# A change to a kernel

A Trainium2 kernel in raw Bass. Each change is traced through the code before it is run; then its result is given, and at the end why.

## The inputs

From the reference program:

~~~python
D_MODEL = 2048
BATCH = 1
SEQ = 512
DEPTH = 2
EPS = 1e-6
GLA_HEADS = 4
GLA_DK = D_MODEL // 16
GLA_DV = D_MODEL // 8
GLA_LOWRANK = 16
GLA_TAU = 16.0
GLA_CHUNK = 64
FOX_HEADS = 8
FOX_DH = D_MODEL // 16
FOX_W = FOX_HEADS * FOX_DH
FOX_BLOCK = 128
S5_WIDTH = D_MODEL
S5_GROUP_CH = 16
S5_GROUPS = S5_WIDTH // S5_GROUP_CH
S5_STATE = 64
N_EVEN = (DEPTH + 1) // 2
N_ODD = DEPTH // 2
AB_SIZES = (GLA_HEADS * GLA_DK, GLA_HEADS * GLA_DK, GLA_HEADS * GLA_DV, GLA_LOWRANK, GLA_HEADS * GLA_DV,
            FOX_W, FOX_W, FOX_W, FOX_HEADS, FOX_W)
AB_IN = sum(AB_SIZES)
MIX_W = GLA_HEADS * GLA_DV + FOX_W
NORM_EPS = 1e-6
BLOCK = 128
LRU_WIDTH = 1024
LRU_BLOCKS = 8
LRU_BLOCK_DIM = LRU_WIDTH // LRU_BLOCKS
CONV_WIDTH = 4
LRU_C = 8.0
SWA_Q_HEADS = 16
SWA_KV_HEADS = 2
SWA_HEAD_DIM = 64
SWA_GROUP = SWA_Q_HEADS // SWA_KV_HEADS
SWA_WIDTH = SWA_Q_HEADS * SWA_HEAD_DIM
SWA_KV_WIDTH = SWA_KV_HEADS * SWA_HEAD_DIM
WINDOW = 128
EVEN_IN = sum(EVEN_SPLITS)
MLA_V = 128
def setup_inputs(seed=0):
    out = dict(first_inputs(seed))
    for name, value in second_inputs(seed + 1).items():
        if name != "x":
            out[name + "_2"] = value
    return out
def setup_inputs(seed=0):
    import zlib
    import numpy as np
    out = dict(_drawn_inputs(seed))
    spreads = {}
    factors = {'ab_norm_g': 5.398,
     'gla_alpha_b': 8.0,
     'gla_head_g': 8.0,
     'fox_f_b': 4.986,
     'c_norm_g': 8.0,
     's5_lambda_re': 64.0,
     's5_lambda_im': 35.216,
     's5_log_step': 36.8,
     's5_b_re': 49.52,
     's5_b_im': 49.832,
     's5_c_re': 49.848,
     's5_c_im': 49.424,
     'glu_b': 8.0,
     'final_norm_g': 4.814,
     'l0_gate_x_b_2': 24.819,
     'l0_gate_a_b_2': 38.659,
     'l0_sinks_2': 8.0,
     'l1_q_norm_2': 8.0,
     'l1_kv_norm_2': 8.0,
     'l1_lambda_q1_2': 8.0,
     'l1_lambda_q2_2': 3.821,
     'l1_subln_2': 29.61}
    for name, (base, spread) in spreads.items():
        noise = np.random.default_rng([zlib.crc32(name.encode()), seed]).standard_normal(out[name].shape)
        drawn = base * np.exp(spread * noise) if base else spread * noise
        out[name] = __import__('jax').numpy.asarray(drawn.astype(out[name].dtype))
    for name, factor in factors.items():
        out[name] = (out[name] * factor).astype(out[name].dtype)
    return out
~~~

## The kernel

This version passes the check below. Parts that the changes do not touch are left out, as marked.

~~~python
from contextlib import ExitStack
import concourse.bass as bass
from concourse import mybir
F32 = mybir.dt.float32
F32R = mybir.dt.float32r
I32 = mybir.dt.int32
ALU = mybir.AluOpType
ACT = mybir.ActivationFunctionType
AX = mybir.AxisListType
P = 128
L = 512
NTOK = L // P
D = 2048
KT = D // P
BLK = 512
MT = BLK // P
PK = 2
RING = 4
AHEAD = 3
EPS = 1e-6
NEG = -1e30
LOWEST = -3e38
GH, GDK, GDV, GRANK, GTAU = 4, 128, 256, 16, 16.0
FH, FD = 8, 128
SG, SC, SP_, ST = 128, 16, 64, 8
SK = L // ST
SPAIR = 8
SSL = SG // (2 * SPAIR)
RB, CW, LRU_C = 8, 4, 8.0
WH, WD, WKV = 16, 64, 2
MH, MNOPE, MROPE, MQR, MKVR = 8, 128, 64, 768, 512
DH, DQK = 8, 64
LAMBDA_INIT = 0.8 - 0.6 * 2.718281828459045 ** -0.3
# ... lines 34 to 40 stand in the diff
ZT_ROWS = 20608
ZN = dict(v=0, fv=1024, u=2048, wv=4096, dv=4224, mv=5248)
ZN_COLS = 6272
class Region:
    def __init__(self, w, kts, c0, blocks, width, form, evac, dst=None, d0=0, arg=None):
        self.w, self.kts, self.c0, self.blocks, self.width = w, kts, c0, blocks, width
# ... lines 47 to 52 stand in the diff
    def cols(self):
        return L if self.form == "T" else self.width
class Attention:
    def __init__(self, *, buf, tiles, heads, comps, dv, scale, key_tiles, products, bias, bias_ready, pool_work, value,
                 kt0, loads, values, units0, jobs0, tiles0, in0, mix, first_wait, sink=None, lam=None, gain=None):
        self.buf, self.tiles, self.heads, self.comps, self.dv, self.scale = buf, tiles, heads, comps, dv, scale
        self.key_tiles, self.products, self.bias, self.bias_ready = key_tiles, products, bias, bias_ready
        self.pool_work, self.value, self.kt0 = pool_work, value, kt0
        self.mix, self.loads, self.values, self.first_wait, self.sink, self.lam, self.gain = mix, loads, values, first_wait, sink, lam, gain
        self.units0, self.jobs0, self.tiles0, self.in0 = units0, jobs0, tiles0, in0
        self.per = heads * NTOK
        self.jobs = tiles * self.per
        self.units = self.jobs * comps
        self.steps = self.jobs + 4
def count_regions(regions):
    piece, bank, stage = 0, [0] * MT, [0] * MT
    for r in regions:
        r.piece0, r.bank0, r.stage0 = piece, list(bank), list(stage)
        piece += r.blocks * r.pieces
        for m in range(r.banks):
            bank[m] += r.blocks
            if r.dst is not None:
                stage[m] += r.blocks
    return piece
VECTORS = dict(
    ab_norm_g=("ab_norm_g", 0, D), c_norm_g=("c_norm_g", 0, D), final_norm_g=("final_norm_g", None, D),
    norm_a=("norm_gains_2", 0, D), norm_b=("norm_gains_2", 1, D), last_g=("final_norm_gain_2", None, D),
    alpha_b=("gla_alpha_b", 0, GH * GDK), head_g=("gla_head_g", 0, GH * GDV), glu_b=("glu_b", 0, D),
    kv_norm=("l1_kv_norm_2", None, MKVR),
    conv_b=("l0_conv_b_2", None, RB * P), lam=("l0_lru_lambda_2", None, RB * P),
    q_norm=("l1_q_norm_2", None, MQR), subln=("l1_subln_2", None, P),
    gx_b=("l0_gate_x_b_2", None, RB * P), ga_b=("l0_gate_a_b_2", None, RB * P),
    conv_w=("l0_conv_w_2", None, CW * RB * P), f_b=("fox_f_b", None, FH))
COL, NROWS = {}, 0
for _name, (_, _, _n) in VECTORS.items():
# ... lines 88 to 91 left out
NCOLS = NROWS + WH
def build(nc, inp, out):
    ctx = ExitStack()
    def sem(name):
        return ctx.enter_context(nc.semaphore(name))
    def dram(name, shape):
        return nc.dram_tensor(name, shape, F32, kind="Internal").ap()
    def sb(name, shape, dtype=F32):
        return ctx.enter_context(nc.sbuf_tensor(name, [P] + shape, dtype))
    def overlay(base, tensors):
        made = {}
        with ExitStack() as scope:
            if base:
                scope.enter_context(nc.sbuf_tensor(f"gap_{base}_{tensors[0][0]}", [P, base // 4], F32))
# ... lines 106 to 112 left out
    negc_dram = dram("negc_dram", (FH, L))
    raw = sb("raw", [RING, PK * BLK])
    whi = sb("whi", [RING, PK * BLK], F32R)
    wlo = sb("wlo", [RING, PK * BLK], F32R)
# ... lines 117 to 119 left out
    cols = sb("cols", [NCOLS])
# ... lines 121 to 125 left out
    rows = sb("rows", [2, P])
# ... lines 127 to 133 left out
    A = overlay(0, [("a_hi", [KT, L], F32R), ("a_lo", [KT, L], F32R)])
    B = overlay(HALF, [("b_hi", [KT, L], F32R), ("b_lo", [KT, L], F32R)])
# ... lines 136 to 138 left out
    AB_HI_LO = {"A": (A["a_hi"], A["a_lo"]), "B": (B["b_hi"], B["b_lo"])}
    X_OF = {"A": (XA["xa"], XA["xa_in"], XA["xa_sq"], XA["xa_n"]),
            "B": (XB["xb"], XB["xb_in"], XB["xb_sq"], XB["xb_n"])}
    pg = [ctx.enter_context(nc.psum_tensor(f"pg{m}", [P, L], F32)) for m in range(MT)]
# ... lines 143 to 145 left out
    raw_in = [sem(f"raw_in{s}") for s in range(RING)]
    hi_ready, lo_ready, w_used = sem("w_hi_ready"), sem("w_lo_ready"), sem("w_used")
# ... lines 148 to 151 left out
    sq_ready, acc_done = sem("squares_ready"), sem("squares_added")
    x_stored = sem("x_stored")
    rs_ready, sd_ready, rstd_ready = sem("square_sum_ready"), sem("deviation_ready"), sem("rstd_ready")
    xn_ready, nh_ready, h_ready = sem("normed_ready"), sem("normed_hi_ready"), sem("normed_lo_ready")
    act_seq, dve_seq = sem("act_seq"), sem("dve_seq")
    glu_in = [sem(f"glu_operands_in{n}") for n in range(2)]
    glu_mid, glu_done, glu_hi, glu_lo = sem("glu_gates"), sem("glu_products"), sem("glu_hi"), sem("glu_lo")
    counts = {}
    def col(name, n=0):
        return cols[:, COL[name] + n:COL[name] + n + 1]
    def serial(eng, s):
        def run(ins):
            counts[s.name] = counts.get(s.name, 0) + 1
            ins.then_inc(s, 1)
            eng.wait_ge(s, counts[s.name])
        return run
    barriers = {}
    def barrier(eng, who):
        barriers[who] = barriers.get(who, 0) + 1
        eng.drain().then_inc(bar, 1)
        eng.wait_ge(bar, 4 * barriers[who])
    def window(w):
        return lambda i, q, c0: w[q * PK * P:(q + 1) * PK * P, bass.ds(c0 + i * BLK, BLK)].rearrange(
            "(k p) n -> p k n", p=P)
    def to_zt(name, row=0):
        return lambda i, m, r: zt[bass.ds(ZT[name] + row + i * BLK + m * P, r.rows(m)), :]
    def to_zn(name):
        return lambda i, m, r: zn[m * P:(m + 1) * P, bass.ds(ZN[name] + i * BLK, r.width)]
    def T(w, c0, n, evac, dst):
        made = []
        if n // BLK:
            made.append(Region(window(w), KT, c0, n // BLK, BLK, "T", evac, to_zt(dst)))
        if n % BLK:
# ... lines 185 to 190 stand in the diff
        return [Region(window(w), KT, 0, D // BLK, BLK, "T", "resid")]
    def as3(name):
        return inp[name][0]
    wab, wc = as3("ab_w_in"), as3("c_w_in")
    w0, w1 = inp["l0_w_in_2"], inp["l1_w_in_2"]
    uq = inp["l1_w_uq_2"].rearrange("(k p) (h c) -> p k h c", p=P, h=MH)
    ukv = inp["l1_w_ukv_2"].rearrange("(k p) (h c) -> p k h c", p=P, h=MH)
# ... lines 198 to 204 stand in the diff
        ("B", resid(as3("ab_w_out"))),
        ("B", N(wc, 0, D, "u") + T(wc, D, D, "silu", "sgate")),
        ("A", [Region(window(as3("glu_w")), KT, 0, D // BLK, BLK, "T", "glu")]),
        ("B", resid(as3("c_w_out"))),
        ("B", T(w0, L0["x"], 1024, "copy", "rx")),
        ("B", T(w0, L0["q"], 1024, "copy", "wq") + T(w0, L0["k"], 128, "copy", "wkv") + N(w0, L0["v"], 128, "wv")),
        ("B", T(w0, L0["gate"], 1024, "silu", "rgate") + T(w0, L0["sgate"], 1024, "silu", "wgate")),
        ("A", resid(inp["l0_w_out_2"])),
        ("A", [Region(window(w1), KT, L1["cq"], 1, BLK, "T", "keep", None, 0, 0),
               Region(window(w1), KT, L1["cq"] + BLK, 1, MQR - BLK, "T", "keep", None, 0, 4),
               Region(window(w1), KT, L1["ckv"], 1, BLK, "T", "keep", None, 0, 6)]
         + T(w1, L1["kr"], MROPE, "copy", "kr")),
        ("A", T(w1, L1["dq"], 1024, "copy", "dq")),
        ("LQ", [Region(heads_of(uq, 4, 0, MNOPE), MQR // P, 0, 2, BLK, "T", "copy", to_zt("qn")),
                Region(heads_of(uq, 8, MNOPE, MROPE), MQR // P, 0, 1, BLK, "T", "copy", to_zt("qr"))]),
        ("LK", [Region(heads_of(ukv, 4, 0, MNOPE), MKVR // P, 0, 2, BLK, "T", "copy", to_zt("kn")),
                Region(heads_of(ukv, 4, MNOPE, P), MKVR // P, 0, 2, BLK, "N", "copy", to_zn("mv"))]),
        ("A", T(w1, L1["dk"], 1024, "copy", "dk") + N(w1, L1["dv"], 1024, "dv")),
        ("A", T(w1, L1["gate"], 1024, "silu", "mgate") + T(w1, L1["dgate"], 1024, "silu", "dgate")),
        ("B", resid(inp["l1_w_out_2"])),
    ]
    (GLA_IN, FOX_IN, AB_GATES, AB_OUT, C_IN, C_GLU, C_OUT, LRU_IN, SWA_IN, L0_GATES, L0_OUT, LATENT_IN, DIFF_Q, MLA_Q, MLA_KV,
     DIFF_KV, L1_GATES, L1_OUT) = range(len(PHASES))
    pieces_in_all = count_regions([r for _, rs in PHASES for r in rs])
    landed, at_slot = [], [0] * RING
    for _, rs in PHASES:
        for r in rs:
            if r.kts != KT:
                r.dmas = PK
            for n in range(r.piece0, r.piece0 + r.blocks * r.pieces):
                at_slot[n % RING] += 16 * r.dmas
                landed.append(at_slot[n % RING])
    def pieces_before(n):
        return PHASES[n][1][0].piece0
    def stores_by(n, m):
        return 16 * sum(r.blocks for _, rs in PHASES[:n + 1] for r in rs if m < r.banks and r.dst is not None)
    def wait_stored(eng, n):
        for m in range(MT):
            eng.wait_ge(stored[m], stores_by(n, m))
    def sp_loads(sp, r):
        for i in range(r.blocks):
            for q in range(r.pieces):
                n = r.piece0 + q + i * r.pieces
                slot = n % RING
                if r.evac == "glu" and i == 0 and q == AHEAD + RING:
                    s5_sp(sp)
# ... lines 251 to 273 stand in the diff
        else:
            eng.wait_ge(bank_ready[m], r.ready0[m] + 1 + i)
    ready = [0] * MT
    for _, rs in PHASES:
        for r in rs:
            r.ready0 = list(ready)
            for m in range(r.banks - 1):
                ready[m] += r.blocks
    def act_piece(act, r, i, q, extra):
        split_hi(act, r.piece0 + i * r.pieces + q + AHEAD)
        if q < r.pieces - 1:
            return
        if r.evac in ("copy", "silu"):
            for m in range(r.banks):
                bank_full(act, r, i, m)
                if r.stage0[m] + i > 0:
                    act.wait_ge(stored[m], 16 * r.stage0[m] + 16 * i)
                nc.scalar.activation(stage[:r.rows(m), m, :r.cols()], pg[m][:r.rows(m), :r.cols()],
                                     ACT.Copy if r.evac == "copy" else ACT.Silu).then_inc(evacd[m], 1)
        elif r.evac == "resid":
            x, _, sq, _ = X_OF["B" if extra["src"] == "A" else "A"]
            for m in range(r.banks):
                act.wait_ge(evacd[m], r.bank0[m] + 1 + i)
                if m >= 2 or i:
                    act.wait_ge(acc_done, extra["acc0"] + m - 1 + i * MT)
                nc.scalar.activation(sq[:, m % 2, :], x[:, i * MT + m, :], ACT.Square).then_inc(sq_ready, 1)
        elif r.evac == "glu":
            for m in range(r.banks):
                bank_full(act, r, i, m)
                if i:
                    act.wait_ge(glu_mid, MT * (i - 1) + m + 1)
                nc.scalar.activation(stage[:, m, :], pg[m][:, :], ACT.Sigmoid,
                                     bias=col("glu_b", MT * i + m)).then_inc(evacd[m], 1)
            for m in range(r.banks):
                n = MT * i + m
                act.wait_ge(glu_done, n + 1)
                nc.scalar.activation(B["b_hi"][:, n, :], G["glu_z"][:, n % 2, :], ACT.Copy).then_inc(glu_hi, 1)
    def dve_piece(dve, r, i, q, extra):
        split_lo(dve, r.piece0 + i * r.pieces + q + AHEAD)
        if q < r.pieces - 1:
            return
        if r.evac == "resid":
            x, xin, _, _ = X_OF["B" if extra["src"] == "A" else "A"]
            for m in range(r.banks):
                bank_full(dve, r, i, m)
                dve.wait_ge(xin_in[m], 16 * (extra["xin0"] + 1) + 16 * i)
                nc.vector.tensor_tensor(x[:, i * MT + m, :], xin[:, m, :], pg[m][:, :], ALU.add).then_inc(evacd[m], 1)
        elif r.evac == "keep":
            for m in range(r.banks):
                bank_full(dve, r, i, m)
                dve.wait_ge(x_stored, 16 * 4)
                nc.vector.tensor_copy(M["latent"][:, r.arg + m, :], pg[m][:, :]).then_inc(evacd[m], 1)
        elif r.evac == "glu":
            for m in range(r.banks):
                n = MT * i + m
                z, g = G["glu_z"][:, n % 2, :], G["glu_g"][:, n % 2, :]
                dve.wait_ge(evacd[m], r.bank0[m] + i + 1)
                dve.wait_ge(glu_in[n % 2], 8 * KT + 32 * (n // 2 + 1))
                nc.vector.tensor_tensor(g, stage[:, m, :], g, ALU.mult).then_inc(glu_mid, 1)
                dve.wait_ge(glu_mid, n + 1)
                nc.vector.tensor_tensor(z, z, g, ALU.mult).then_inc(glu_done, 1)
                dve.wait_ge(glu_hi, n + 1)
                nc.vector.tensor_tensor(B["b_lo"][:, n, :], z, B["b_hi"][:, n, :].bitcast(F32),
                                        ALU.subtract).then_inc(glu_lo, 1)
    def pe_piece(pe, r, i, q, extra):
        hi, lo = extra["hilo"]
        n = r.piece0 + q + i * r.pieces
        slot = n % RING
        pe.wait_ge(lo_ready, n + 1)
        for m in range(r.banks):
            if q == 0 and r.bank0[m] + i > 0:
                pe.wait_ge(evacd[m], r.bank0[m] + i)
            for k in range(PK):
                kt = q * PK + k
                if m == 0 and i == 0 and extra["ready"] is not None and r is extra["first"]:
                    pe.wait_ge(extra["ready"][0], extra["ready"][1] + kt + 1)
# ... lines 350 to 361 stand in the diff
            elif q == r.pieces - 1:
                ins.then_inc(bank_ready[m], 1)
    def pool_piece(pool, r, i, q, extra):
        if r.evac == "resid" and q == 0:
            _, xin, _, _ = X_OF["B" if extra["src"] == "A" else "A"]
            if i == 0:
                pool.wait_ge(w_used, r.piece0)
            for m in range(r.banks):
                pool.wait_ge(evacd[m], r.bank0[m] + i)
                pool.dma_start(xin[:, m, :], extra["old"][(i * MT + m) * P:(i * MT + m + 1) * P, :]).then_inc(xin_in[m], 16)
        if r.evac == "glu" and q == 0:
            for m in range(r.banks):
                n = MT * i + m
                if n >= 2:
                    pool.wait_ge(glu_lo, n - 1)
                for name, src in (("glu_z", "z"), ("glu_g", "sgate")):
                    pool.dma_start(G[name][:, n % 2, :], zt[ZT[src] + n * P:ZT[src] + (n + 1) * P, :]).then_inc(glu_in[n % 2], 16)
        if q < r.pieces - 1:
            return
        if r.dst is not None:
            for m in range(r.banks):
                pool.wait_ge(evacd[m], r.bank0[m] + 1 + i)
                pool.dma_start(r.dst(i, m, r), stage[:r.rows(m), m, :r.cols()]).then_inc(stored[m], 16)
        elif r.evac == "resid":
            _, _, sq, _ = X_OF["B" if extra["src"] == "A" else "A"]
            for m in range(r.banks):
                pool.wait_ge(sq_ready, extra["acc0"] + m + 1 + i * MT)
                if m or i or extra["acc0"]:
                    pool.wait_ge(acc_done, extra["acc0"] + m + i * MT)
                if i == 0 and m == 0:
                    nc.gpsimd.tensor_copy(acc[:, :], sq[:, 0, :]).then_inc(acc_done, 1)
                else:
                    nc.gpsimd.tensor_tensor(acc[:, :], acc[:, :], sq[:, m % 2, :], ALU.add).then_inc(acc_done, 1)
    norms = {"n": 0}
    def squares_act(act, x, sq, base):
        for kt in range(KT):
# ... lines 398 to 403 left out
        for kt in range(KT):
# ... lines 405 to 424 left out
    def split_norm_dve(dve, x, xn, gain, hi, lo, j, done):
        def sub(kt):
            dve.wait_ge(nh_ready, done + kt + 1)
            nc.vector.tensor_tensor(lo[:, kt, :], xn[:, kt % 2, :], hi[:, kt, :].bitcast(F32),
                                    ALU.subtract).then_inc(h_ready, 1)
        for kt in range(KT):
# ... lines 431 to 437 left out
    def split_norm_act(act, xn, hi, j, done):
        for kt in range(KT):
            act.wait_ge(xn_ready, xn_after[j] + kt + 1)
            nc.scalar.activation(hi[:, kt, :], xn[:, kt % 2, :], ACT.Copy).then_inc(nh_ready, 1)
    def scale_x_dve(dve, x, gain, j):
        for kt in range(KT):
# ... lines 444 to 453 left out
    def turn_in_pe(pe):
        pe.wait_ge(ident_in, 16)
        pe.wait_ge(made, 1)
        for n in range(4 * NTOK + 2):
# ... lines 458 to 466 left out
            if n == VECTORS_AFTER:
                pe.wait_ge(consts_in, 16 * NCONST)
                for r in range(2):
                    w = min(NROWS - r * P, P)
                    ins = nc.tensor.transpose(pg[3][:, r * P:r * P + w], rows[:w, r, :], ident[:w, :w])
                ins.then_inc(cols_turned, 1)
            if n >= 2:
# ... lines 474 to 477 left out
                nc.tensor.matmul(pg[t][:, :], ones[:, :], XB["xb_sq"][:, n % 2, :], start=(c == 0),
# ... lines 479 to 490 left out
    def turn_in_dve(dve):
        run = serial(dve, dve_seq)
        def add_up(t):
            dve.wait_ge(rs_ready, 4 * (t + 1))
            a = acc[:, t * P:(t + 1) * P]
            run(nc.vector.tensor_copy(a, pg[t][:, :P]))
            for k in range(1, 4):
                ins = nc.vector.tensor_tensor(a, a, pg[t][:, k * P:(k + 1) * P], ALU.add)
                run(ins) if k < 3 else ins.then_inc(acc_done, KT // NTOK)
        for n in range(4 * NTOK):
# ... lines 501 to 504 left out
            if n == VECTORS_AFTER:
                dve.wait_ge(cols_turned, 1)
                nc.vector.tensor_copy(cols[:, :NROWS], pg[3][:, :NROWS]).then_inc(cols_ready, 1)
# ... lines 508 to 524 left out
    def turn_out_act(act, tok):
        for n in range(4 * NTOK):
# ... lines 527 to 530 left out
            nc.scalar.activation(tok[:, t % 2, 4 * c * P:4 * (c + 1) * P], pm[1 + n % 3][:, :], ACT.Copy).then_inc(yt_ev, 1)
# ... lines 532 to 540 left out
    def in_turn(steps):
        for _ in steps:
            pass
    def between(stage_steps, filler, count, pieces, lead=0):
# ... lines 545 to 548 left out
        for n, _ in enumerate(stage_steps):
            while done < pieces and (done - lead) * count < (n + 1) * (pieces - lead):
# ... lines 551 to 561 left out
        for kt in range(KT):
# ... lines 563 to 570 left out
    def mix_dve(dve, n, lo):
        def low(kt):
            dve.wait_ge(mix_hi, KT * n + kt + 1)
            nc.vector.tensor_tensor(lo[:, kt, :], EXM["mx_o"][:, kt % 3, :], mix_hi_of(n)[:, kt, :].bitcast(F32),
                                    ALU.subtract).then_inc(mix_lo, 1)
        for kt in range(KT):
# ... lines 577 to 585 left out
    def mix_hi_of(n):
        return (B["b_hi"], A["a_hi"], B["b_hi"])[n]
    def mix_act(act, n):
        for kt in range(KT):
# ... lines 590 to 593 left out
            nc.scalar.activation(mix_hi_of(n)[:, kt, :], EXM["mx_o"][:, kt % 3, :], ACT.Copy).then_inc(mix_hi, 1)
            yield
    def mix_pe(pe):
        for kt in range(KT):
# ... lines 598 to 616 left out
    ff_z, ff_t, ff_c, ff_one = (V0["g_ff"][:FH, m, :] for m in range(4))
    def forget_read(dve):
# ... lines 619 to 621 left out
        nc.vector.tensor_scalar(ff_z, ff_z, cols[:FH, COL["f_b"]:COL["f_b"] + 1], None, ALU.add).then_inc(ff_read, 1)
    def forget_sums(dve):
# ... lines 624 to 626 left out
        run(nc.vector.tensor_tensor(ff_z, ff_z, ff_t, ALU.subtract))
# ... lines 628 to 630 left out
    def gla_pool(pool):
# ... lines 632 to 634 left out
        pool.dma_start(EX0["g_lr"][:GRANK, :], zt[ZT["lr"]:ZT["lr"] + GRANK, :]).then_inc(shared_in, 16)
        pool.dma_start(EX0["g_up"][:GRANK, :], inp["gla_alpha_up"][0]).then_inc(shared_in, 16)
        pool.dma_start(EX0["g_masks"][:, :, :], inp["masks"].rearrange("p (l j) -> p l j", l=LEVELS)).then_inc(shared_in, 16)
        def load_head(h):
# ... lines 639 to 641 left out
            pool.dma_start(V0["g_q"][:, s, :], zt[ZT["q"] + h * P:ZT["q"] + (h + 1) * P, :]).then_inc(gla_in[s], 16)
            pool.dma_start(V0["g_k"][:, s, :], zt[ZT["k"] + h * P:ZT["k"] + (h + 1) * P, :]).then_inc(gla_in[s], 16)
# ... lines 644 to 648 left out
        for h in range(GH):
            s = h % 2
            for lv in range(1, LEVELS + 1):
# ... lines 652 to 661 left out
                if lv == 3 and h == 0:
                    pool.dma_start(ff_z, zt[ZT["ff"]:ZT["ff"] + FH, :]).then_inc(ff_in, 16)
# ... lines 664 to 674 left out
    def gla_pe(pe):
        def gate_logits(h):
# ... lines 677 to 680 left out
            nc.tensor.matmul(pm[0][:, :], EX0["g_up"][:GRANK, h * P:(h + 1) * P], EX0["g_lr"][:GRANK, :],
# ... lines 682 to 754 left out
    def gla_act(act):
        run = serial(act, act_seq)
        def gate_ln(h):
# ... lines 758 to 766 left out
            if forget:
                nc.scalar.activation(ff_t, ff_t, ACT.Ln, bias=onecol[:FH, 0:1]).then_inc(ff_ln, 1)
# ... lines 769 to 774 left out
        def copy_kt(h):
            act.wait_ge(gkt_ready, h + 1)
            nc.scalar.activation(V0["g_kt"][:, :, :], pm[1][:, :], ACT.Copy).then_inc(gktok_ready, 1)
# ... lines 778 to 813 left out
    def gla_dve(dve):
# ... lines 815 to 828 left out
        def log_decays(h):
# ... lines 830 to 837 left out
            tt(V0["g_kd"][:, :].rearrange("p (c t) -> p c t", t=P), b3, b3[:, :, P - 1:P].broadcast_to([P, NTOK, P]),
               ALU.subtract).then_inc(gdl_ready, 1)
# ... lines 840 to 846 left out
        def diff(h, lv):
# ... lines 848 to 853 left out
            tt(V0["g_e"][:, n % 2, :].rearrange("p (c t) -> p c t", t=2 * step), v,
               v[:, :, step - 1:step].broadcast_to([P, L // (2 * step), 2 * step]), ALU.subtract).then_inc(gd_ready, 1)
# ... lines 856 to 921 left out
    att = dict(
# ... lines 923 to 926 left out
    def head_rows(name):
        return lambda t: zt[ZT[name] + t * P:ZT[name] + (t + 1) * P, :]
    def place(a, j):
        return j // a.per, j // NTOK % a.heads, j % NTOK
    def att_pe(pe, a):
# ... lines 932 to 942 left out
        def turn(j):
            _, count = a.key_tiles(place(a, j)[2])
# ... lines 945 to 955 left out
        def pv(j):
# ... lines 957 to 962 left out
            rows = slice(h * a.dv, (h + 1) * a.dv)
            for b in range(count):
                ins = nc.tensor.matmul(pm[3][rows, qb * P:(qb + 1) * P], a.value(t, h, first + b),
# ... lines 966 to 982 left out
    def att_act(act, a):
        run = serial(act, act_seq)
        def exp(u):
            n = a.units0 + u
            t, h, _ = place(a, u // a.comps)
# ... lines 988 to 996 left out
        def copy(j):
            n = a.jobs0 + j
            _, count = a.key_tiles(place(a, j)[2])
# ... lines 1000 to 1002 left out
            nc.scalar.activation(a.buf["pt"][:, n % 2, :count * P], pm[2][:, :count * P],
                                 ACT.Copy).then_inc(att["copied"], 1)
        def take(t):
            act.wait_ge(att["pv"], a.jobs0 + (t + 1) * a.per)
            if a.gain is not None:
# ... lines 1008 to 1012 left out
                nc.scalar.activation(a.buf["raw"][:, t % 2, :], pm[3][:, :], ACT.Copy).then_inc(att["freed"], 1)
            else:
                if a.kt0 + t >= 2:
                    act.wait_ge(mix_out[t % 2], tile_stored(a.mix, a.kt0 + t - 2))
                nc.scalar.activation(a.buf["o"][:, t % 2, :], pm[3][:, :], ACT.Copy).then_inc(att["freed"], 1)
# ... lines 1018 to 1022 left out
        for j in range(a.steps):
# ... lines 1024 to 1028 left out
            if 2 <= j <= a.jobs + 1:
                copy(j - 2)
# ... lines 1031 to 1033 left out
    def att_dve(dve, a):
# ... lines 1035 to 1037 left out
        def maxes(u):
# ... lines 1039 to 1041 left out
            _, count = a.key_tiles(qb)
# ... lines 1043 to 1052 left out
        def norm(u):
            n = a.units0 + u
            _, count = a.key_tiles(place(a, u // a.comps)[2])
# ... lines 1056 to 1069 left out
        def gained(t):
# ... lines 1071 to 1076 left out
            vec.scalar_tensor_tensor(out=o, in0=a.buf["raw"][:, t % 2, :], scalar=a.gain, in1=rstd[:, :],
# ... lines 1078 to 1088 left out
    def att_pool(pool, a):
        def load_operands(t):
            if a.tiles0 + t >= 2:
                pool.wait_ge(att["nmax"], a.units0 + max(t - 1, 0) * a.per * a.comps)
            for dst, src in a.loads[0](t):
                pool.dma_start(dst, src).then_inc(att_in[t % 2], 16)
        def load_values(t):
            if a.tiles0 + t >= 2:
                pool.wait_ge(att["pv"], a.jobs0 + max(t - 1, 0) * a.per)
            for dst, src in a.values(t):
                pool.dma_start(dst, src).then_inc(att_in[t % 2], 16)
# ... lines 1100 to 1126 left out
    def fox_loads(t):
        s = t % 2
        rows = lambda name: zt[ZT[name] + t * P:ZT[name] + (t + 1) * P, :]
        return [(V1["f_nc"][:, s, :], negc_dram[t:t + 1, :].broadcast_to([P, L])),
                (V1["f_q"][:, s, :], rows("fq")), (V1["f_k"][:, s, :], rows("fk"))]
# ... lines 1132 to 1139 left out
    def fox_bias_pool(pool, t):
        pool.wait_ge(att_in[t % 2], 64 * (t // 2) + 48)
        for qb in range(NTOK):
            at = qb * (qb + 1) // 2 * P
            ins = nc.gpsimd.tensor_tensor(V1["f_bias"][:, t % 2, at:at + (qb + 1) * P], V1["f_nc"][:, t % 2, :(qb + 1) * P],
                                          wide[:, (NTOK - 1 - qb) * P:], ALU.add)
            ins.then_inc(fb_ready, 1)
    FOX = Attention(
        buf=dict(p=V1["f_p"], pt=V1["f_pt"], o=V1["f_o"], small=V1["f_small"]), tiles=FH, heads=1, comps=1, dv=FD,
# ... lines 1149 to 1163 left out
    def lru_pool(pool):
# ... lines 1165 to 1169 left out
        def load(n):
# ... lines 1171 to 1174 left out
            pool.dma_start(V2["r_x"][:, s, CW - 1:], zt[ZT["rx"] + n * P:ZT["rx"] + (n + 1) * P, :]).then_inc(ru_in[s], 16)
# ... lines 1176 to 1196 left out
    def lru_act(act):
        sp = V2["r_sp"]
        run = serial(act, act_seq)
        act.wait_ge(ru_e, 3)
        run(nc.scalar.activation(sp[:, 0, :], cols[:, COL["lam"]:COL["lam"] + RB], ACT.Abs))
# ... lines 1202 to 1227 left out
    def lru_dve(dve):
        run = serial(dve, dve_seq)
        vec, sp = nc.vector, V2["r_sp"]
# ... lines 1231 to 1248 left out
        vec.tensor_scalar(sp[:, 1, :], cols[:, COL["lam"]:COL["lam"] + RB], -1.0, 0.0, ALU.mult, ALU.max).then_inc(ru_e, 1)
        for pair in range(RB // 2 + 1):
# ... lines 1251 to 1268 left out
            at = lambda name, n: V2[name][:, n % 4, :]
            dve.wait_ge(ru_a, 4 * pair)
            for n in last:
                run(vec.tensor_tensor(V2["r_m"][:, n % 2, :], at("r_a", n), at("r_a", n), ALU.mult))
                vec.scalar_tensor_tensor(out=at("r_r", n), in0=V2["r_m"][:, n % 2, :], scalar=1.0, in1=at("r_r", n), op0=ALU.add,
                                         op1=ALU.mult).then_inc(ru_m, 1)
            for n in last:
                run(vec.tensor_tensor(at("r_i", n), at("r_i", n), at("r_y", n), ALU.mult))
            for n in last:
                dve.wait_ge(ru_q, n + 1)
                run(vec.tensor_tensor(at("r_i", n), at("r_i", n), at("r_r", n), ALU.mult))
                if n >= 2:
                    dve.wait_ge(mix_out[n % 2], tile_stored(1, n - 2))
                vec.tensor_tensor_scan(V2["r_o"][:, n % 2, :], at("r_a", n), at("r_i", n), 0.0, ALU.mult, ALU.add).then_inc(ru_o, 1)
# ... lines 1283 to 1286 left out
    def swa_first(pool):
# ... lines 1288 to 1291 left out
        pool.dma_start(V3["w_k"][:WD, :, :], zt[ZT["wkv"]:ZT["wkv"] + WKV * WD, :].rearrange("(n d) t -> d n t", d=WD)).then_inc(shared_in, 16)
        pool.dma_start(V3["w_v"][:, :, :], zn[:, ZN["wv"]:ZN["wv"] + WKV * WD].rearrange("(b p) c -> p b c", p=P)).then_inc(shared_in, 16)
    def swa_loads(t):
        s = t % 2
        return [(V3["w_q"][:WD, s, :, :], zt[ZT["wq"] + t * P:ZT["wq"] + (t + 1) * P, :].rearrange("(h d) t -> d h t", d=WD))]
# ... lines 1297 to 1300 left out
    SWA = Attention(
        buf=dict(p=V3["w_p"], pt=V3["w_pt"], o=V3["w_o"], small=V3["w_small"]), tiles=WH // 2, heads=2, comps=1, dv=WD,
# ... lines 1303 to 1313 left out
    lt_sq, lt_ss, lt_sd, lt_n, lt_hi, lt_lo = (sem(f"latent_{n}") for n in ("squares", "sum", "deviation", "normed", "hi", "lo"))
    LATENTS = [(0, 6, MQR, "q_norm"), (6, 4, MKVR, "kv_norm")]
    LATENT_STEPS = 11
    LATENT_EVACS = [PHASES[LATENT_IN][1][2].bank0[m] + 1 for m in range(MT)]
    def latent_part(part, g):
        return M["lq_" + part][:, g, :] if g < 6 else M["lk_" + part][:, g - 6, :]
    def latent_pe(pe):
        for j, (first, n, _, _) in enumerate(LATENTS):
# ... lines 1322 to 1327 left out
    def latent_act(act):
        for j, (first, n, width, _) in enumerate(LATENTS):
            for g in range(first, first + n):
# ... lines 1331 to 1338 left out
                if g == first + n - 1:
                    act.wait_ge(lt_ss, first + n)
                    nc.scalar.activation(EXL["l_rs"][:, j, :], pm[j][:, :], ACT.Sqrt, scale=1.0 / width,
                                         bias=eps[:, 0:1]).then_inc(lt_sd, 1)
                yield
        for g in range(10):
            act.wait_ge(lt_n, g + 1)
            nc.scalar.activation(latent_part("hi", g), EXL["l_n"][:, g % 2, :], ACT.Copy).then_inc(lt_hi, 1)
        yield
    def latent_dve(dve):
# ... lines 1349 to 1351 left out
        for j, (first, n, _, gain) in enumerate(LATENTS):
            dve.wait_ge(lt_sd, j + 1)
            run(nc.vector.reciprocal(EXL["l_rs"][:, j, :], EXL["l_rs"][:, j, :]))
            for g in range(first, first + n):
# ... lines 1356 to 1361 left out
                nc.vector.tensor_tensor(latent_part("lo", g), EXL["l_n"][:, g % 2, :], latent_part("hi", g).bitcast(F32),
                                        ALU.subtract).then_inc(lt_lo, 1)
# ... lines 1364 to 1373 left out
    def rope_loads(act):
        wait_stored(act, MLA_Q)
        act.wait_ge(w_used, pieces_before(DIFF_KV))
        qr = zt[ZT["qr"]:ZT["qr"] + MH * MROPE, :].rearrange("(j r) t -> r j t", r=P)
        kr = zt[ZT["kr"]:ZT["kr"] + MROPE, :]
# ... lines 1379 to 1389 left out
    def rope_dve(dve):
# ... lines 1391 to 1405 left out
        run(vec.tensor_tensor(l[:, 5:6], l[:, 3:4], l[:, 2:3], ALU.subtract))
# ... lines 1407 to 1411 left out
    def rows_of(name, t):
        return zt[ZT[name] + t * P:ZT[name] + (t + 1) * P, :]
# ... lines 1414 to 1426 left out
    buf4 = dict(p=V4["m_p"], pt=V4["m_pt"], o=V4["m_o"], small=V4["m_small"], sq=V4["m_sq"], raw=V4["m_raw"])
# ... lines 1428 to 1447 left out
    NG = 2 * SPAIR
# ... lines 1449 to 1498 left out
    def s5_pre_dve(dve):
# ... lines 1500 to 1535 left out
        for out_, a, b, op in ((S_CR, (S_NR, S_LR), (None, S_LI), ALU.add), (S_CI, (None, S_LR), (S_NR, S_LI), ALU.subtract)):
# ... lines 1537 to 1557 left out
    def spread(eng, blocks, done):
        by_g = V6["s_MG"][:, :, :].rearrange("p (j g) x -> p g j x", g=2)
        for b in blocks:
            i, g = b // 2, b % 2
            eng.dma_start(by_g[i * SC:(i + 1) * SC, g, :, i * SC:], V6["s_K"][g * SC:(g + 1) * SC, :, :P - i * SC]).then_inc(done, 16)
    def s5_sp(sp):
        sp.wait_ge(bar, 4 * BARRIERS_BEFORE_S5)
        for sl in range(SSL + 1):
            if sl < SSL:
# ... lines 1567 to 1571 left out
                for n, name in enumerate(("s5_b_re", "s5_b_im")):
                    src = inp[name][0, g0:g0 + NG].rearrange("(j g) p c -> g p j c", g=2)
                    for g in range(2):
                        sp.dma_start(V5["s_b"][g * SP_:(g + 1) * SP_, n, :, :], src[g]).then_inc(s5_in, 16)
                sp.dma_start(V5["s_u"][:SK, :, :], zn[:, ZN["u"] + sl * CH:ZN["u"] + (sl + 1) * CH].rearrange(
                    "(k t) c -> k t c", t=ST)).then_inc(s5_in, 16)
                for n, name in enumerate(("s5_c_re", "s5_c_im")):
                    for r in range(2):
                        src = inp[name][0, g0 + 8 * r:g0 + 8 * r + 8].rearrange("g c p -> (g c) p")
                        for twice in range(2):
                            sp.dma_start(V5["s_cn"][:, 2 * n + r, twice * SP_:(twice + 1) * SP_], src).then_inc(s5_in, 16)
# ... lines 1583 to 1588 left out
    def s5_pool(pool):
        def store_z(sl):
            pool.wait_ge(s5_ze, 2 * sl + 2)
            rows_of = zt[ZT["z"] + sl * CH:ZT["z"] + (sl + 1) * CH, :].rearrange("(j g c) t -> g j c t", g=2, c=SC)
# ... lines 1593 to 1608 left out
    def s5_pe(pe):
        def turn_c(sl):
# ... lines 1611 to 1613 left out
            for n in range(2):
                for r in range(2):
                    ins = nc.tensor.transpose(pg[2][:, (2 * n + r) * P:(2 * n + r + 1) * P], V5["s_cn"][:, 2 * n + r, :], ident[:, :])
            ins.then_inc(s5_ct, 1)
        def turn_u(sl):
# ... lines 1619 to 1621 left out
            for g in range(NG):
                ins = nc.tensor.transpose(pg[g // 8][:, g % 8 * SK:(g % 8 + 1) * SK], V8["s_ug"][:SK, g, :],
                                          ident[:SK, :SK])
            ins.then_inc(s5_ut, 1)
        def turn_y(sl):
            pe.wait_ge(s5_ye, sl + 1)
            for i in range(ST):
                ins = nc.tensor.transpose(pg[2 + i // 4][:, i % 4 * P:(i % 4 + 1) * P], V8["s_y"][:, i, :], ident[:, :])
# ... lines 1630 to 1633 left out
        for sl in range(SSL):
# ... lines 1635 to 1645 left out
            for n in range(2):
                for g in range(NG):
                    rows = slice(g % 2 * SP_, (g % 2 + 1) * SP_)
                    ins = nc.tensor.matmul(pg[n][rows, g // 2 * SK:(g // 2 + 1) * SK], V6["s_BT"][:, n, g // 2, rows],
# ... lines 1650 to 1675 left out
    def s5_act(act):
        run = serial(act, act_seq)
        def u_by_group(sl):
# ... lines 1679 to 1681 left out
            nc.scalar.activation(V8["s_ug"][:SK, :, :].rearrange("k g (t c) -> k g t c", c=SC),
                                 V5["s_u"][:SK, :, :].rearrange("k t (g c) -> k g t c", c=SC), ACT.Copy).then_inc(s5_ug, 1)
        def gelu(sl):
            if sl:
                act.wait_ge(s5_zs, 32 * sl)
            for h in range(2):
                act.wait_ge(s5_yt, 2 * sl + h + 1)
                nc.scalar.activation(V7["s_z"][:, :, :].rearrange("p g (k t) -> p t g k", t=ST)[:, 4 * h:4 * h + 4],
                                     pg[2 + h][:, :].rearrange("p (t g k) -> p t g k", t=4, g=2),
                                     ACT.Gelu_apprx_tanh).then_inc(s5_ze, 1)
        u_by_group(0)
        for sl in range(SSL):
            act.wait_ge(s5_bt, sl + 1)
            for n in range(4):
                ins = nc.scalar.activation(V6["s_BT"][:, n // 2, n % 2 * 4:n % 2 * 4 + 4, :], pm[n][:, :], ACT.Copy)
                run(ins)
            for g in range(2):
                rows = slice(g * SP_, (g + 1) * SP_)
                ins = nc.scalar.activation(V5["s_BP"][rows, :, :, g, :], V5["s_B"][rows, :, :, :], ACT.Copy)
                run(ins) if g == 0 else ins.then_inc(s5_bte, 1)
            act.wait_ge(s5_ut, sl + 1)
            for h in range(2):
                ins = nc.scalar.activation(V6["s_UT"][:, 8 * h:8 * h + 8, :], pg[h][:, :], ACT.Copy)
# ... lines 1705 to 1713 left out
            for h in range(2):
                ins = nc.scalar.activation(V6["s_K"][:2 * SC, 4 * h:4 * h + 4, :], pm[h][:2 * SC, :], ACT.Copy)
# ... lines 1716 to 1723 left out
            for h in range(2):
                ins = nc.scalar.activation(
                    V8["s_y"][:, :, :].rearrange("p t (j c) -> p j t c", c=SC)[:, 4 * h:4 * h + 4],
                    pm[2 + h][:, :].rearrange("p (j t c) -> p j t c", j=4, t=ST), ACT.Copy)
                run(ins) if h == 0 else ins.then_inc(s5_ye, 1)
        gelu(SSL - 1)
    def s5_dve(dve):
# ... lines 1731 to 1733 left out
        for sl in range(SSL):
# ... lines 1735 to 1738 left out
            for n in range(2):
                for g in range(2):
                    rows = slice(g * SP_, (g + 1) * SP_)
                    ins = vec.tensor_copy(V5["s_c"][rows, n, :, :],
                                        pg[2][rows, 2 * n * P:2 * (n + 1) * P].rearrange("p (j g c) -> p j g c", g=2, c=SC)[:, :, g, :])
# ... lines 1744 to 1747 left out
            for n in range(2):
                run(tt(t[:, 0, :, 0, :], V5["s_b"][:, n, :, :], over_c(S_CR), ALU.mult))
                run(tt(t[:, 1, :, 0, :], V5["s_b"][:, 1 - n, :, :], over_c(S_CI), ALU.mult))
                run(tt(V5["s_B"][:, n, :, :], t[:, 0, :, 0, :], t[:, 1, :, 0, :], ALU.subtract if n == 0 else ALU.add))
            power = lambda table, c, n: V6[table][:, c, :n, js].rearrange("p e j -> p j e").unsqueeze(3).broadcast_to([P, SPAIR, n, SC])
            for n in range(2):
# ... lines 1754 to 1756 left out
                ins = tt(V5["s_L"][:, n, :, :, :], t[:, 0, :, :ST, :], t[:, 1, :, :ST, :], ALU.subtract if n == 0 else ALU.add)
# ... lines 1758 to 1767 left out
            for n in range(2):
# ... lines 1769 to 1771 left out
                if n == 0:
                    run(tt(V5["s_C"][:, 0, :, :, :], t[:, 0, :, :, :], t[:, 1, :, :, :], ALU.subtract))
                else:
                    vec.scalar_tensor_tensor(out=V5["s_C"][:, 1, :, :, :], in0=t[:, 0, :, :, :], scalar=-1.0,
                                             in1=t[:, 1, :, :, :], op0=ALU.mult, op1=ALU.subtract).then_inc(s5_c, 1)
# ... lines 1777 to 1779 left out
            v = lambda n: pg[n][:, :].rearrange("p (j k) -> p j k", j=SPAIR)
            for n in range(2):
                run(tt(w[:, n, :, :], v(n), cs[:, 0, :, :], ALU.mult))
                run(tt(w2[:, n, :, :], v(1 - n), cs[:, 1, :, :], ALU.mult))
                run(tt(w[:, n, :, :], w[:, n, :, :], w2[:, n, :, :], ALU.add if n == 0 else ALU.subtract))
# ... lines 1785 to 1790 left out
            for n in range(2):
                run(tt(w[:, 0, :, :m], w2[:, n, :, :m], cs[:, 0, :, :m], ALU.mult))
                run(tt(w[:, 1, :, :m], w2[:, 1 - n, :, :m], cs[:, 1, :, :m], ALU.mult))
                for g in range(2):
                    rows = slice(g * SP_, (g + 1) * SP_)
                    ins = tt(x[rows, n, :, g, 1:], w[rows, 0, :, :m], w[rows, 1, :, :m], ALU.subtract if n == 0 else ALU.add)
                    run(ins) if n + g < 2 else ins.then_inc(s5_xp, 1)
            dve.wait_ge(s5_xp, sl + 1)
    def z_pool(pool):
        for kt in range(KT):
            if kt >= 2:
                pool.wait_ge(h_ready, H0_Z + kt - 1)
            pool.dma_start(G["glu_z"][:, kt % 2, :], zt[ZT["z"] + kt * P:ZT["z"] + (kt + 1) * P, :]).then_inc(glu_in[kt % 2], 16)
    def z_act(act):
        for kt in range(KT):
            act.wait_ge(glu_in[kt % 2], 16 * (kt // 2 + 1))
            nc.scalar.activation(A["a_hi"][:, kt, :], G["glu_z"][:, kt % 2, :], ACT.Copy).then_inc(nh_ready, 1)
    def z_dve(dve):
        for kt in range(KT):
            dve.wait_ge(nh_ready, H0_Z + kt + 1)
            nc.vector.tensor_tensor(A["a_lo"][:, kt, :], G["glu_z"][:, kt % 2, :], A["a_hi"][:, kt, :].bitcast(F32),
                                    ALU.subtract).then_inc(h_ready, 1)
    H0 = {0: 0, 1: 16, "z": 32, 3: 48, 4: 64}
    H0_Z = H0["z"]
    DETAILS = {
        GLA_IN: dict(ready=(h_ready, H0[0])), AB_OUT: dict(old=xds[0], acc0=16, xin0=0, ready=(mix_lo, 0)),
        C_IN: dict(ready=(h_ready, H0[1])), C_GLU: dict(ready=(h_ready, H0["z"])), C_OUT: dict(old=xds[1], acc0=32, xin0=4),
        LRU_IN: dict(ready=(h_ready, H0[3])), L0_OUT: dict(old=xds[2], acc0=64, xin0=8, ready=(mix_lo, KT)),
        LATENT_IN: dict(ready=(h_ready, H0[4])), MLA_Q: dict(ready=(lt_lo, 0)), MLA_KV: dict(ready=(lt_lo, 6)),
        L1_OUT: dict(old=xds[3], acc0=80, xin0=12, ready=(mix_lo, 2 * KT))}
    def details(n):
        d = dict(ready=None, old=None, acc0=0, xin0=0)
        d.update(DETAILS.get(n, {}))
        side, regions = PHASES[n]
        d["src"], d["first"] = side, regions[0]
        d["hilo"] = {"A": AB_HI_LO["A"], "B": AB_HI_LO["B"], "LQ": (M["lq_hi"], M["lq_lo"]),
                     "LK": (M["lk_hi"], M["lk_lo"])}[side]
        return d
    def products(eng, n, piece):
        d = details(n)
        for r in PHASES[n][1]:
            for i in range(r.blocks):
                for q in range(r.pieces):
                    piece(eng, r, i, q, d)
                    yield
    def pieces_of(n):
        return sum(r.blocks * r.pieces for r in PHASES[n][1])
# ... lines 1838 to 1853 left out
    def mixed(steps, eng, piece, n):
        rest = products(eng, n, piece)
        for kt, _ in enumerate(steps):
            if kt % PK:
# ... lines 1858 to 1861 left out
    def _(sp):
        sp.dma_start(ident[:, :], inp["ident"]).then_inc(ident_in, 16)
        sp.wait_ge(made, 5)
        for name, (src, index, n) in VECTORS.items():
            v = inp[src] if index is None else inp[src][index]
            if len(v.shape) == 2:
                v = v.rearrange("a b -> (a b)")
            row, width = COL[name], min(n, P)
            sp.dma_start(rows[row % P:row % P + n // width, row // P, :width],
                         v.rearrange("(k p) -> k p", p=width)).then_inc(consts_in, 16)
        sp.dma_start(cols[:, COL["sinks"]:COL["sinks"] + WH],
# ... lines 1873 to 1875 left out
        for _, regions in PHASES:
# ... lines 1877 to 1879 left out
    def _(pool):
# ... lines 1881 to 1885 left out
        mixed(mix_pool(pool, 0, ZT["gate"], AB_GATES), pool, pool_piece, AB_OUT)
# ... lines 1887 to 1904 left out
        mixed(mix_pool(pool, 1, ZT["rgate"], L0_GATES), pool, pool_piece, L0_OUT)
# ... lines 1906 to 1912 left out
        mixed(mix_pool(pool, 2, ZT["mgate"], L1_GATES), pool, pool_piece, L1_OUT)
        turn_out_pool(pool, XB["xb_tok"])
    @block.tensor
    def _(pe):
# ... lines 1917 to 1947 left out
    def _(act):
# ... lines 1949 to 1952 left out
        split_norm_act(act, XB["xb_n"], A["a_hi"], 0, 0)
# ... lines 1954 to 1977 left out
        split_norm_act(act, XB["xb_n"], A["a_hi"], 4, 64)
# ... lines 1979 to 1989 left out
    def _(dve):
# ... lines 1991 to 1994 left out
        nc.vector.memset(rows[:, :, :], 0.0).then_inc(made, 1)
        turn_in_dve(dve)
        rstd_dve(dve, 0)
        split_norm_dve(dve, XB["xb"], XB["xb_n"], "ab_norm_g", A["a_hi"], A["a_lo"], 0, 0)
# ... lines 1999 to 2020 left out
        mixed(mix_dve(dve, 1, A["a_lo"]), dve, dve_piece, L0_OUT)
        rstd_dve(dve, 4)
        split_norm_dve(dve, XB["xb"], XB["xb_n"], "norm_b", A["a_hi"], A["a_lo"], 4, 64)
# ... lines 2024 to 2040 left out
def shape_constants():
# ... lines 2042 to 2044 left out
    before = np.where(k > q, 0.0, NEG).astype(np.float32)
# ... lines 2046 to 2056 left out
    steps = np.broadcast_to(np.arange(SK, dtype=np.float32), (P, SK)).copy()
    return {"ident": np.eye(P, dtype=np.float32), "wide": wide, "band": np.concatenate([before, causal], 1),
            "masks": masks.reshape(P, -1), "rope": rope.reshape(P, -1), "steps": steps}
def kernel(**inputs):
# ... lines 2061 to 2067 left out
    for name, a in given.items():
        arrays["in_" + name] = a
        inp[name] = nc.dram_tensor("in_" + name, a.shape, mybir.dt.from_np(a.dtype), kind="ExternalInput").ap()
# ... lines 2071 to 2074 left out
~~~

## The check

Each version is built for the chip and then run in the instruction-level simulator with its race detector on. The run must end, and the outputs must be finite and agree with the reference within bounds. A version can fail by a data race, a semaphore race, a deadlock, NaN or inf, wrong values, a read of memory that it has not written, or a refusal by the build. The simulator fills memory that was never written with NaN and refuses most reads of bytes that still belong to an earlier tile.

## Change 1, to the kernel above

~~~diff
--- before.py
+++ after.py
@@ -34,7 +34,7 @@
 AB = dict(q=0, k=512, v=1024, lr=2048, gate=2064, fq=3088, fk=4112, fv=5136, ff=6160, fgate=6168)
 L0 = dict(x=0, gate=1024, q=2048, k=3072, v=3200, sgate=3328)
 L1 = dict(cq=0, ckv=768, kr=1280, gate=1344, dq=2368, dk=3392, dv=4416, dgate=5440)
-ZT = dict(lr=0, ff=128, q=256, k=768, gate=1280, fgate=2304, fq=3328, fk=4352,
+ZT = dict(lr=0, ff=16, q=256, k=768, gate=1280, fgate=2304, fq=3328, fk=4352,
           sgate=5376, z=7424,
           rx=9472, rgate=10496, wgate=11520, wq=12544, wkv=13568,
           kr=13824, mgate=13952, dgate=14976, dq=16000, dk=17024, qn=18048, qr=19072, kn=19584)
@@ -47,6 +47,7 @@
         self.form, self.evac, self.dst, self.d0, self.arg = form, evac, dst, d0, arg
         self.pieces = kts // PK
         self.dmas = 1
+        self.joined = None
         self.banks = -(-width // P) if form == "T" else MT
     def rows(self, m):
         return min(P, self.width - m * P) if self.form == "T" else P
@@ -185,6 +186,14 @@
             lo = n // BLK * BLK
             made.append(Region(window(w), KT, c0 + lo, 1, n % BLK, "T", evac, to_zt(dst, lo)))
         return made
+    def beside_in_one(w, parts, evac, dst):
+        r = Region(window(w), KT, parts[0][0], 1, sum(n for _, n in parts), "T", evac, to_zt(dst))
+        r.joined, at = [], 0
+        for c0, n in parts:
+            r.joined.append((at, n, c0))
+            at += n
+        r.dmas = len(parts)
+        return [r]
     def N(w, c0, n, dst):
         return [Region(window(w), KT, c0, max(n // BLK, 1), min(n, BLK), "N", "copy", to_zn(dst))]
     def resid(w):
@@ -198,7 +207,7 @@
     def heads_of(w, n, c0, width):
         return lambda i, q, _: w[:, q * PK:(q + 1) * PK, i * n:(i + 1) * n, c0:c0 + width]
     PHASES = [
-        ("A", T(wab, AB["lr"], GRANK, "copy", "lr") + T(wab, AB["ff"], FH, "copy", "ff")
+        ("A", beside_in_one(wab, [(AB["lr"], GRANK), (AB["ff"], FH)], "copy", "lr")
          + T(wab, AB["q"], 1024, "copy", "q") + N(wab, AB["v"], 1024, "v")),
         ("A", T(wab, AB["fq"], 2048, "copy", "fq") + N(wab, AB["fv"], 1024, "fv")),
         ("A", T(wab, AB["gate"], 1024, "silu", "gate") + T(wab, AB["fgate"], 1024, "silu", "fgate")),
@@ -251,23 +260,31 @@
                 if n >= RING:
                     sp.wait_ge(lo_ready, n - RING + 1)
                 src = r.w(i, q, r.c0)
-                if r.dmas == PK:
+                if r.joined:
+                    for at, width, c0 in r.joined:
+                        sp.dma_start(raw[:, slot, :].rearrange("p (k n) -> p k n", k=PK)[:, :, at:at + width],
+                                     r.w(i, q, c0)[:, :, :width]).then_inc(raw_in[slot], 16)
+                elif r.dmas == PK:
                     for k in range(PK):
                         sp.dma_start(raw[:, slot, k * BLK:(k + 1) * BLK].rearrange("p (h c) -> p h c", h=src.shape[2]),
                                      src[:, k]).then_inc(raw_in[slot], 16)
                 else:
-                    sp.dma_start(raw[:, slot, :].rearrange("p (k n) -> p k n", k=PK), src).then_inc(raw_in[slot], 16)
+                    sp.dma_start(raw[:, slot, :].rearrange("p (k n) -> p k n", k=PK)[:, :, :r.width],
+                                 src[:, :, :r.width]).then_inc(raw_in[slot], 16)
+    used_columns = [r.width for _, rs in PHASES for r in rs for _ in range(r.blocks * r.pieces)]
+    def used(ring, n):
+        w = used_columns[n]
+        return ring[:, n % RING, :] if w == BLK else ring[:, n % RING, :].rearrange("p (k c) -> p k c", k=PK)[:, :, :w]
     def split_hi(act, n):
         if n < pieces_in_all:
             act.wait_ge(raw_in[n % RING], landed[n])
             if n >= RING:
                 act.wait_ge(w_used, n - RING + 1)
-            nc.scalar.activation(whi[:, n % RING, :], raw[:, n % RING, :], ACT.Copy).then_inc(hi_ready, 1)
+            nc.scalar.activation(used(whi, n), used(raw, n), ACT.Copy).then_inc(hi_ready, 1)
     def split_lo(dve, n):
         if n < pieces_in_all:
             dve.wait_ge(hi_ready, n + 1)
-            nc.vector.tensor_tensor(wlo[:, n % RING, :], raw[:, n % RING, :], whi[:, n % RING, :].bitcast(F32),
-                                    ALU.subtract).then_inc(lo_ready, 1)
+            nc.vector.tensor_tensor(used(wlo, n), used(raw, n), used(whi, n).bitcast(F32), ALU.subtract).then_inc(lo_ready, 1)
     def bank_full(eng, r, i, m):
         if m == r.banks - 1:
             eng.wait_ge(w_used, r.piece0 + r.pieces + i * r.pieces)
@@ -350,12 +367,12 @@
                 for n_pass, (ws, hs) in enumerate(((whi, hi), (whi, lo), (wlo, hi))):
                     c = k * BLK
                     if r.form == "T":
-                        lhsT = ws[:, slot, c + m * P:c + (m + 1) * P]
+                        lhsT = ws[:, slot, c + m * P:c + m * P + r.rows(m)]
                         rhs = hs[:, kt, :]
                     else:
                         lhsT = hs[:, kt, m * P:(m + 1) * P]
                         rhs = ws[:, slot, c:c + r.width]
-                    ins = nc.tensor.matmul(pg[m][:, :r.cols()], lhsT, rhs, start=(kt == 0 and n_pass == 0),
+                    ins = nc.tensor.matmul(pg[m][:r.rows(m), :r.cols()], lhsT, rhs, start=(kt == 0 and n_pass == 0),
                                            stop=(kt == r.kts - 1 and n_pass == 2))
             if m == r.banks - 1:
                 ins.then_inc(w_used, 1)
~~~

### Trace

1. The diff, hunk by hunk.
 - ZT: `ff=128` becomes `ff=16`, a row offset in DRAM tensor `zt`.
 - Region: new field `joined = None`.
 - `beside_in_one`: one "T" region whose pieces come from several column ranges, with `dmas = len(parts)`.
 - PHASES[GLA_IN]: the two regions lr (16 columns) and ff (8) become one of width 24.
 - `sp_loads`: a joined branch, and ordinary loads cut to `r.width`; touches `raw`, `raw_in[slot]`.
 - `used`, `split_hi`, `split_lo`: the splits cover only used columns of `raw`, `whi`, `wlo`.
 - `pe_piece`: `lhsT` takes `r.rows(m)` columns, and the output is `pg[m][:r.rows(m), ...]`.

2. Layout in `zt`. Does the joined store put ff where its reader looks? `to_zt("lr")` gives `zt[0 + 0 + 0 : +r.rows(0)]`, and `r.rows(0) = min(128, 24 - 0) = 24`. Rows 0..15 hold lr and 16..23 hold ff, because `joined` is [(0, 16, 2048), (16, 8, 6160)]. Readers: `zt[ZT["lr"]:ZT["lr"] + GRANK, :]` reads 0..15, and `zt[ZT["ff"]:ZT["ff"] + FH, :]` reads 16..23. The next name, q, starts at 256. Both readers find the right rows under their names.

3. Piece and bank counts. The joined region has 16/2 = 8 pieces, where two regions had 16, so every later `piece0` drops by 8. That is a multiple of RING = 4, so slots are unchanged. Does anything printed hold an absolute piece number? `bank_full` uses `r.piece0`, `pieces_before` reads `piece0`, `LATENT_EVACS` reads `bank0`, and `stores_by` sums blocks over `m < r.banks`. Bank 0 loses one evacuation and one store, and `bank0`, `stage0` and `ready0` are recomputed from the same list. The AHEAD and RING test in `sp_loads` uses `q`, not a global number. All printed counts follow the list.

4. Load counts. `landed` adds `16 * r.dmas`. The joined region has kts = 16 = KT, so `if r.kts != KT` leaves its `dmas = 2`. For piece 0, two DMAs each add 16 to `raw_in[0]`, and `landed[0] = 32`. Piece 4 on slot 0 has 64, and piece 8 (first of q, one DMA) has 80. Since `PK` is also 2, could the joined piece take the `r.dmas == PK` branch? `if r.joined:` comes first. Could piece 4's increments satisfy piece 0's wait? SP waits `lo_ready >= 1` before issuing piece 4, DVE's piece 0 follows `hi_ready`, and that follows ACT's wait for 32. The Trainium skill's DMA page states that only the full increment means that all data has landed; 32 is the full count of both. Closed for first and later trips.

5. Load shapes. The destination is `[128, 2, 512]` cut to columns 0..15, then 16..23: disjoint bytes in both k halves. The source is `window(w)` with 512 columns from 2048 or from 6160, then cut to 16 or 8. AB_IN is 512+512+1024+16+1024+3072+8+1024 = 7192, and 6160 + 512 = 6672 is inside. For a plain region of width 128 (`wkv`), both sides are [128, 2, 128]. For width 512 the slices are whole. The innermost runs are contiguous, and partitions stay in dim 0. Regions with kts 6 or 4 keep their own branch; their widths are all BLK, so all of the slot is written.

6. Split coverage. Does any instruction now read columns that nobody wrote? For piece 0, `used(raw, 0)` is [128, 2, 24], exactly columns 0..23 and 512..535. ACT writes those of `whi`; DVE reads the same and writes those of `wlo`. PE at q = 0, k = 1, m = 0 has c = 512 and takes `ws[:, slot, 512:536]`. The old slice to 640 would have read unwritten columns; the new bound stops at 536. Middle trips: `MQR - BLK` = 256 has 2 banks of 128 columns, so c..c+256; `kr` takes 64; `wkv` 128; N form `wv` reads `c:c + 128`. Last trip: L1_OUT has width 512 and all slices full. Written and read ranges agree in every kind of region. `used_columns` is built in phase, region, block, piece order, the order of `piece0`.

7. Reuse of slots. `whi` at piece n is rewritten after `w_used >= n - RING + 1`, and `wlo` by DVE after `hi_ready >= n + 1`, which ACT gives after that same wait. A slot going from width 24 to 512 (piece 8 on slot 0) is under the same two chains: `lo_ready >= 5` for `raw`, `w_used >= 5` for `whi`. Leftover columns of a wider piece are not read by a narrower one.

8. Operand legality. ACT and DVE receive [128, 2, w] patterns with element step 1 and a row step of 512, partitions from dim 0; the bitcast keeps 4 bytes. F32R data still comes from the ACT and DVE writes. Matmul: stationary [128, 24], moving [128, 512], output `pg[0][:24, :512]`, starting at partition 0: shapes agree, one bank of 2 KiB. With width 64, output is 64 rows.

9. PSUM bits. With M = 24, the first matmul's `start` clears only quadrant 0 of the bank, by the Trainium skill's PSUM page. Could stale bits in quadrants 1..3 spoil the next region? The q region's kt = 0 matmul has `start=True` on 128 rows and clears all four. Accumulation of kt 0..15 with three passes stays in quadrant 0 for the joined group. Evacuation reads `pg[m][:r.rows(m), :r.cols()]`, 24 rows, so the unwritten rows are never read. For the kept latents, rows are 128 on every bank.

10. Waits for the first region. `details` sets `first = regions[0]`, now the joined region, so PE still waits `h_ready >= kt + 1` for kt 0..15. ACT writes `stage[:24, 0, :]`, increments `evacd[0]` to 1, and Pool stores 24 rows after `evacd[0] >= 1`. The q region has `stage0[0] = 1` and ACT waits `stored[0] >= 16`; PE waits `evacd[0] >= 1` before bank 0. The waits guarding the `zt` loads in `gla_pool` are left out; the printed `wait_stored` totals are computed from regions.

11. Weighing. No place followed ends in a fault. The riskiest new access is PE's read of the partly filled ring slot. `lhsT = ws[:, slot, c + m * P:c + m * P + r.rows(m)]` closes it, with `used` writing exactly those columns. Remaining doubt is the builder's view of strided, bitcast patterns and the left-out lines. The forecast is that this version ends and agrees with the reference.

Verdict before the run: it passes the check (chance of passing: 90 in 100).

### Result

The version passed the check. It also gave the right result on a Trainium2 chip.

## Why change 1 passed

A near version read memory that it had not written, or went out of bounds:

~~~text
RuntimeError: Attempt to read data for sbuf tensor whi (id: 7) accessed memory that's partially uninitialized
~~~

From that version to this one:

~~~diff
--- before.py
+++ after.py
@@ -270,5 +270,6 @@
                                      src[:, k]).then_inc(raw_in[slot], 16)
                 else:
-                    sp.dma_start(raw[:, slot, :].rearrange("p (k n) -> p k n", k=PK), src).then_inc(raw_in[slot], 16)
+                    sp.dma_start(raw[:, slot, :].rearrange("p (k n) -> p k n", k=PK)[:, :, :r.width],
+                                 src[:, :, :r.width]).then_inc(raw_in[slot], 16)
     used_columns = [r.width for _, rs in PHASES for r in rs for _ in range(r.blocks * r.pieces)]
     def used(ring, n):
@@ -367,10 +368,10 @@
                     c = k * BLK
                     if r.form == "T":
-                        lhsT = ws[:, slot, c + m * P:c + (m + 1) * P]
+                        lhsT = ws[:, slot, c + m * P:c + m * P + r.rows(m)]
                         rhs = hs[:, kt, :]
                     else:
                         lhsT = hs[:, kt, m * P:(m + 1) * P]
                         rhs = ws[:, slot, c:c + r.width]
-                    ins = nc.tensor.matmul(pg[m][:, :r.cols()], lhsT, rhs, start=(kt == 0 and n_pass == 0),
+                    ins = nc.tensor.matmul(pg[m][:r.rows(m), :r.cols()], lhsT, rhs, start=(kt == 0 and n_pass == 0),
                                            stop=(kt == r.kts - 1 and n_pass == 2))
             if m == r.banks - 1:
~~~

The easiest place to break was PE's read of the ring slot. The splits now write only `used(whi, n)` and `used(wlo, n)`, so for the joined region (16 + 8 = 24 columns) each slot holds fresh columns 0..23 and 512..535. PE must read no more. The line `lhsT = ws[:, slot, c + m * P:c + m * P + r.rows(m)]` reads 0..23 for k = 0 and 512..535 for k = 1, since `r.rows(0)` is 24; the output `pg[m][:r.rows(m), :r.cols()]` shrinks to 24 rows to match.

The near version kept `c + m * P:c + (m + 1) * P`, that is 0..127 and 512..639. At piece 0 columns 24..127 of `whi` had never been written by any instruction. Its message names `whi` as "partially uninitialized", which is that read; the PE matmul as the reader is likely, as the message names no instruction. The near version also loaded plain regions at full width, but the splits already cut those to `r.width`, so that hunk is not what the message shows.

The deciding rule, that a read of unwritten bytes is refused, comes from the check and the message. The ranges come from the code.

The trace in hindsight. The forecast was right. Step 6 decided it: it set the 24 written columns against the old slice "to 640" and the new bound 536, and step 11 named the same line as the riskiest. The near version's message bears this out. Recounted: 8 pieces instead of 16, `landed` 32, 64, then 80 on slot 0, AB_IN 7192 and `zt` rows 16..23 for ff all hold. Step 10 left the waits before the `zt` loads in `gla_pool` to left-out lines. The result settles that doubt for this run, and step 11's about strided, bitcast patterns in the build; the chip's right result is reported too.

To carry over. When a change narrows what is written into a reused buffer, recount every reader's slice, matmul stationary operands included, against the narrowed columns for the smallest width, on the first trip when the slot has no older data.
